# A change to a kernel

A Trainium2 kernel in raw Bass. Each change is traced through the code before it is run; then its result is given, and at the end why.

## The inputs

From the reference program:

~~~python
D_MODEL = 1024
BATCH = 1
SEQ = 256
DEPTH = 1
F32 = jnp.float32
RMS_EPS = 1e-6
N_ATTN_HEADS = 8
ATTN_HEAD_DIM = 64
ATTN_W = N_ATTN_HEADS * ATTN_HEAD_DIM
IDX_HEADS = 16
IDX_DIM = 32
IDX_Q = IDX_HEADS * IDX_DIM
TOPK_MAX = 256
Q_BLOCK = 64
N_BUCKETS = 32
MAX_DISTANCE = 128
RWKV_HEADS = 8
RWKV_HEAD = 64
RWKV_W = RWKV_HEADS * RWKV_HEAD
DECAY_LORA = 64
ICLR_LORA = 64
GATE_LORA = 128
RWKV_IN = 3 * RWKV_W + DECAY_LORA + ICLR_LORA + GATE_LORA
GN_EPS = 64e-5
RWKV_START = 3 * ATTN_W + IDX_Q + IDX_DIM + IDX_HEADS
N_IN = RWKV_START + RWKV_IN + 2 * D_MODEL
IN_SPLITS = (ATTN_W, 2 * ATTN_W, 3 * ATTN_W, 3 * ATTN_W + IDX_Q,
             3 * ATTN_W + IDX_Q + IDX_DIM, RWKV_START,
             RWKV_START + RWKV_IN, RWKV_START + RWKV_IN + D_MODEL)
RWKV_SPLITS = (RWKV_W, 2 * RWKV_W, 3 * RWKV_W, 3 * RWKV_W + DECAY_LORA,
               3 * RWKV_W + DECAY_LORA + ICLR_LORA)
N_EXPERTS = 64
N_GROUPS = 8
TOPK_GROUPS = 4
MOE_TOPK = 8
EXPERT_FF = 256
def setup_inputs(seed=0):
    out = dict(first_inputs(seed))
    for name, value in second_inputs(seed + 1).items():
        if name != "x":
            out[name + "_2"] = value
    return out
def setup_inputs(seed=0):
    import zlib
    import numpy as np
    out = dict(_drawn_inputs(seed))
    spreads = {}
    factors = {'k_k': 5.738,
     'k_a': 5.149,
     'lnx_g': 5.054,
     'lnx_b': 5.701,
     'ev_norm_2': 2.919,
     'diff_lq1_2': 8.0,
     'diff_subln_2': 5.138,
     'mla_g_cq_2': 8.0,
     'mla_g_ckv_2': 8.0,
     'od_norm_2': 6.136,
     'xa_norm_2': 8.0,
     'xa_mem_norm_2': 8.0,
     'final_norm_2': 2.819}
    for name, (base, spread) in spreads.items():
        noise = np.random.default_rng([zlib.crc32(name.encode()), seed]).standard_normal(out[name].shape)
        drawn = base * np.exp(spread * noise) if base else spread * noise
        out[name] = jnp.asarray(drawn.astype(out[name].dtype))
    for name, factor in factors.items():
        out[name] = (out[name] * factor).astype(out[name].dtype)
    return out
~~~

## The kernel

This version passes the check below. Parts that the changes do not touch are left out, as marked.

~~~python
import math
from contextlib import ExitStack
import numpy as np
import concourse.bass as bass
from concourse import mybir
F32 = mybir.dt.float32
FR = mybir.dt.float32r
I32 = mybir.dt.int32
ACT = mybir.ActivationFunctionType
ALU = mybir.AluOpType
AX = mybir.AxisListType
P = 128
S = 256
# ... lines 14 to 23 left out
NE = 64
# ... lines 25 to 133 left out
class Stage:
# ... lines 135 to 151 left out
    def sbuf(self, name, shape, dtype=F32):
        return self.ctx.enter_context(self.nc.sbuf_tensor(f"{self.name}_{name}", shape, dtype))
    def sem(self, name):
        sem = self.ctx.enter_context(self.nc.semaphore(f"{self.name}_{name}"))
# ... lines 156 to 167 left out
class Weights:
    def __init__(self, nc, ctx):
        self.slots = ctx.enter_context(nc.sbuf_tensor("weight_ring", [P, RING, SLOT], F32))
        self.landed = [ctx.enter_context(nc.semaphore(f"weights_landed_{i}")) for i in range(RING)]
# ... lines 172 to 180 left out
    def plan(self, stage, key, source, chunks, cols):
        self.index[key] = len(self.items)
        self.items.append((stage, source, chunks, cols))
    def view(self, key):
        n = self.index[key]
        _, _, chunks, cols = self.items[n]
        return self.slots[:, n % RING, 0:chunks * cols].rearrange("p (c n) -> p c n", c=chunks)
# ... lines 188 to 190 left out
    def load(self, sp, n):
        _, source, chunks, cols = self.items[n]
        if n >= RING:
            sp.wait_ge(self.filled, self.done_at[n - RING])
        dst = self.slots[:, n % RING, 0:chunks * cols].rearrange("p (c n) -> p c n", c=chunks)
# ... lines 196 to 207 left out
class Hybrid:
    def __init__(self, nc, dram, out):
# ... lines 210 to 212 left out
        self.psum = self.ctx.enter_context(nc.psum_tensor("psum", [P, 8, 512], F32))
# ... lines 214 to 219 left out
    def plan_weights(self):
# ... lines 221 to 251 left out
        def expert(s, h, name, how, chunks, cols):
# ... lines 253 to 257 left out
            w.plan("moe", (name, s, h), source, chunks, cols)
# ... lines 259 to 309 left out
    def products(self, name, units):
# ... lines 311 to 322 left out
        with Stage(nc, name) as st:
# ... lines 324 to 341 left out
            def halves(t, item):
                _, _, chunks, cols = w.items[w.index[items[item]]]
                return t[:, item % 2, 0:chunks * cols].rearrange("p (c n) -> p c n", c=chunks)
# ... lines 345 to 360 left out
            with nc.Block() as block:
                self.weight_loads(block, name)
                @block.tensor
                def _(pe):
                    for i, u in enumerate(units):
# ... lines 366 to 368 left out
                        bank, it = self.psum[:, i % BANKS, :], u["item"]
# ... lines 370 to 384 left out
                def drains(eng, who):
# ... lines 386 to 396 left out
                    for i, u in enumerate(units):
                        upto(u["item"] + 1)
                        if u["engine"] == who:
# ... lines 400 to 402 left out
                            u["drain"](eng, self.psum[:, i % BANKS, :], chain).then_inc(drained[who], 1)
# ... lines 404 to 409 left out
    def start(self):
        nc, d, w, ps = self.nc, self.dram, self.w, self.psum
# ... lines 412 to 414 left out
        self.ident = K("identity", [P, P])
        self.strict = K("strict_mask", [P, TT, S])
# ... lines 417 to 432 left out
        with Stage(nc, "start") as st:
# ... lines 434 to 437 left out
            m4, cols = st.sbuf("modulation_rows", [P, 512]), st.sbuf("modulation_columns", [P, 2, DC])
# ... lines 439 to 454 left out
            ones = self.strict[:, 0, P:S]
# ... lines 456 to 459 left out
            with nc.Block() as block:
                self.weight_loads(block, "mod1")
                @block.scalar
                def _(act):
                    act.dma_start(c1[:], d["c"][0].rearrange("(p c) -> p c", p=P)).then_inc(c_landed, 16)
                    act.dma_start(self.ident[:], d["c_ident"]).then_inc(ident_landed, 16)
# ... lines 466 to 470 left out
                    act.dma_start(self.strict[:], d["c_strict"]).then_inc(strict_landed, 16)
# ... lines 472 to 475 left out
                    nc.scalar.activation(stat[:, 7:8], self.ident[:, 0:1], ACT.Sqrt)
# ... lines 477 to 486 left out
                    for c in range(4, DC):
                        nc.scalar.activation(self.hT[:, c, :], self.hT[:, c, :], ACT.Identity, bias=cols[:, 0, c:c + 1],
                                             scale=cols[:, 1, c:c + 1]).then_inc(act_done, 1)
                    act.wait_ge(act_done, 4)
                @block.tensor
                def _(pe):
                    pe.wait_ge(ident_landed, 16)
                    pe.wait_ge(x_landed, 16 * TT)
                    for c in range(DC):
                        for t in range(TT):
                            o = (c % 2) * S + t * P
                            mm = nc.tensor.transpose(ps[:, c // 2, o:o + P], self.x[:, t, bass.DynSlice(c, P, DC)], self.ident[:, :])
# ... lines 499 to 509 left out
                    for v in range(2):
                        for half in range(2):
                            j = 2 * v + half
                            for c in range(DC):
                                mm = nc.tensor.matmul(ps[half * DH:(half + 1) * DH, 6, v * DC + c:v * DC + c + 1],
                                                      m4[:, bass.DynSlice(c, DH, DC)], self.ident[:, 32 * j:32 * j + 1],
# ... lines 516 to 518 left out
                    nc.tensor.transpose(ps[:, 7, 0:NCOL], rows[:, :], self.ident[0:NCOL, 0:NCOL]).then_inc(rows_turned, 1)
                @block.vector
                def _(dve):
                    v, ch = nc.vector, Chain(dve, steps)
                    dve.wait_ge(ident_landed, 16)
                    v.tensor_copy(self.pick[:], self.ident[0:12, 0:12].unsqueeze(2).to_broadcast([12, 12, 32])).then_inc(repeated, 1)
# ... lines 525 to 533 left out
                    for t in range(TT):
                        v.tensor_scalar(diag[:, t, :], self.ident[:], stat[:, 2 + t:3 + t], None, ALU.mult).then_inc(diag_made, 1)
# ... lines 536 to 546 left out
                    ch.step(v.tensor_copy(cols[:].rearrange("p v c -> p (v c)"), ps[:, 6, 0:2 * DC]))
                    v.scalar_tensor_tensor(out=cols[:, 1, :], in0=cols[:, 1, :], scalar=1.0, in1=gain[:], op0=ALU.add,
                                           op1=ALU.mult).then_inc(cols_made, 1)
                    dve.wait_ge(cols_made, 1)
                    for c in range(4):
                        ch.step(v.tensor_scalar(self.hT[:, c, :], self.hT[:, c, :], cols[:, 1, c:c + 1], cols[:, 0, c:c + 1],
# ... lines 553 to 556 left out
    def matvec(self, pe, key, bank, k):
# ... lines 558 to 560 left out
        for j in range(4):
            mm = nc.tensor.matmul(self.psum[32 * j:32 * j + 32, bank, :], self.c32[:, k, :], wv[:, 0, j * 512:(j + 1) * 512],
                                  start=(k == 0), stop=False, skip_group_check=True)
        if k == DC - 1:
            part = 0 if key[0] == "mod1" else 1 + key[1] // DC
            for j in range(4):
                mm = nc.tensor.matmul(self.psum[32 * j:32 * j + 32, bank, :], self.pick[:, 4 * part + j, :], self.brow[:, :],
# ... lines 568 to 577 left out
    def norm(self, name, x, dst, gain_dram, modulate=None, out_dram=None, tokens=None, normed=None, also=None):
        nc = self.nc
        with Stage(nc, name) as st:
# ... lines 581 to 584 left out
            landed, stored = st.sem("gain_landed"), st.sem("stored")
            half_sum, summed, rooted, ready, turned = (st.sem(s) for s in ("half_summed", "summed", "rooted", "ready", "turned"))
            drained, steps = {"act": st.sem("drained_by_act"), "dve": st.sem("drained_by_dve")}, st.sem("dve_steps")
            with nc.Block() as block:
                self.weight_loads(block, name)
                def drain(eng, who, copy):
                    for b in range(0 if who == "dve" else 1, 4, 2):
                        eng.wait_ge(turned, b + 1)
                        copy(dst[:, 2 * b:2 * b + 2, :],
                             self.psum[:, b, :].rearrange("p (c s) -> p c s", c=2)).then_inc(drained[who], 1)
                    eng.wait_ge(drained[who], 2)
                @block.scalar
                def _(act):
# ... lines 598 to 601 left out
                    nc.scalar.activation(stat[:, 7:8], self.ident[:, 0:1], ACT.Sqrt)
                    act.wait_ge(summed, 1)
                    nc.scalar.activation(stat[:, 2:4], stat[:, 0:2], ACT.Sqrt).then_inc(rooted, 1)
                    if out_dram is not None:
                        for t in range(TT):
                            act.wait_ge(ready, t + 1)
                            act.dma_start(out_dram[:, t, :], y[:, t, :]).then_inc(stored, 16)
                        act.wait_ge(stored, 16 * TT)
# ... lines 610 to 617 left out
                    dve.wait_ge(half_sum, 1)
                    nc.vector.tensor_scalar(stat[:, 0:2], stat[:, 0:2], 1.0 / D, 1e-6, ALU.mult, ALU.add).then_inc(summed, 1)
                    dve.wait_ge(summed, 1)
                    dve.wait_ge(landed, 16)
                    if modulate is not None:
                        ch.step(nc.vector.scalar_tensor_tensor(out=g[:], in0=modulate[1], scalar=1.0, in1=g[:],
                                                               op0=ALU.add, op1=ALU.mult))
                    self.inverse_root(dve, ch, rooted, 1, stat[:, 0:2], stat[:, 2:4], stat[:, 4:6])
                    for t in range(TT):
                        last = nc.vector.scalar_tensor_tensor(out=done[:, t, :], in0=x[:, t, :], scalar=stat[:, 2 + t:3 + t],
                                                              in1=g[:], op0=ALU.mult, op1=ALU.mult)
                        if modulate is not None:
                            ch.step(last)
                            last = nc.vector.tensor_tensor(y[:, t, :], y[:, t, :], modulate[0], ALU.add)
                        last.then_inc(ready, 1)
                    dve.wait_ge(ready, TT)
                    if dst is not None:
                        drain(dve, "dve", nc.vector.tensor_copy)
# ... lines 636 to 641 stand in the diff
                                for c in range(2):
                                    mm = nc.tensor.transpose(self.psum[:, b, c * S + t * P:c * S + (t + 1) * P],
# ... lines 644 to 649 stand in the diff
            g, stat, sq = st.sbuf("gain", [P, DC]), st.sbuf("stat", [P, 8]), st.sbuf("square", [P, TT, D])
            diag, factor = st.sbuf("diagonal", [P, TT, P]), st.sbuf("factor", [P, S])
            landed, summed, rooted, diag_made, turned, spread, steps, half_sum = (st.sem(s) for s in (
                "gain_landed", "summed", "rooted", "diagonal_made", "turned", "factors_spread", "dve_steps", "half_summed"))
            ones = self.strict[:, 0, P:S]
            with nc.Block() as block:
                self.weight_loads(block, name)
                @block.tensor
                def _(pe):
                    for c in range(DC):
                        for t in range(TT):
# ... lines 661 to 669 stand in the diff
                    nc.scalar.activation(sq[:, 1, :], x[:, 1, :], ACT.Square, accum_out=stat[:, 1:2]).then_inc(half_sum, 1)
                    nc.scalar.activation(stat[:, 7:8], self.ident[:, 0:1], ACT.Sqrt)
                    act.wait_ge(summed, 1)
                    nc.scalar.activation(stat[:, 2:4], stat[:, 0:2], ACT.Sqrt).then_inc(rooted, 1)
                @block.vector
                def _(dve):
                    v, ch = nc.vector, Chain(dve, steps)
                    ch.step(v.tensor_tensor_reduce(out=sq[:, 0, :], in0=x[:, 0, :], in1=x[:, 0, :], scale=1.0, scalar=0.0,
                                                   op0=ALU.mult, op1=ALU.add, accum_out=stat[:, 0:1]))
                    dve.wait_ge(half_sum, 1)
                    v.tensor_scalar(stat[:, 0:2], stat[:, 0:2], 1.0 / D, 1e-6, ALU.mult, ALU.add).then_inc(summed, 1)
                    dve.wait_ge(summed, 1)
                    self.inverse_root(dve, ch, rooted, 1, stat[:, 0:2], stat[:, 2:4], stat[:, 4:6])
                    for t in range(TT):
                        v.tensor_scalar(diag[:, t, :], self.ident[:], stat[:, 2 + t:3 + t], None, ALU.mult).then_inc(diag_made, 1)
                    dve.wait_ge(spread, 1)
                    ch.step(v.tensor_copy(factor[:], ps[:, 4, 0:S]))
                    dve.wait_ge(landed, 16)
# ... lines 688 to 694 left out
    def norm_twice(self, loads, early):
        nc, ps, d = self.nc, self.psum, self.dram
        x, dst = self.x, self.hT
        with Stage(nc, "ev_norm") as st:
            g, gc, ge = st.sbuf("gain", [P, D]), st.sbuf("gain_columns", [P, DC]), st.sbuf("even_gain_columns", [P, DC])
            y, sq, stat = st.sbuf("gained", [P, TT, D]), st.sbuf("square", [P, D]), st.sbuf("stat", [P, 16])
            sq2 = st.sbuf("square_by_dve", [P, D])
            diag, factor = st.sbuf("diagonal", [P, TT, P]), st.sbuf("factor", [P, S])
            (landed, columns_landed, summed, rooted, diag_made, turned, spread, steps, sums, gained, scaled, unit_made) = (
                st.sem(s) for s in ("gain_landed", "gain_columns_landed", "summed", "rooted", "diagonal_made", "turned",
                                    "factors_spread", "dve_steps", "sums_by_act", "gained", "tokens_scaled", "memory_kv_made"))
            unit_at = self.count_unit(6)
            ones = self.strict[:, 0, P:S]
            with nc.Block() as block:
                self.weight_loads(block, "ev_norm")
                @block.tensor
                def _(pe):
                    for c in range(DC):
                        for t in range(TT):
# ... lines 714 to 719 stand in the diff
                    self.memory_unit(pe, 6, 7)
                @block.scalar
                def _(act):
                    act.dma_start(g[:], d["final_g"].partition_broadcast(P)).then_inc(landed, 16)
                    act.dma_start(gc[:], d["final_g"].rearrange("(p c) -> p c", p=P)).then_inc(columns_landed, 16)
                    act.dma_start(ge[:], d["ev_norm_2"][0].rearrange("(p c) -> p c", p=P)).then_inc(columns_landed, 16)
                    for t in range(TT):
                        if t:
                            act.wait_ge(sums, t)
                        nc.scalar.activation(sq[:], x[:, t, :], ACT.Square, accum_out=stat[:, t:t + 1]).then_inc(sums, 1)
                    act.wait_ge(gained, 1)
                    act.wait_ge(sums, TT)
                    nc.scalar.activation(sq[:], y[:, 0, :], ACT.Square, accum_out=stat[:, 2:3]).then_inc(sums, 1)
                    nc.scalar.activation(stat[:, 15:16], self.ident[:, 0:1], ACT.Sqrt)
                    act.wait_ge(summed, 1)
                    nc.scalar.activation(stat[:, 4:8], stat[:, 0:4], ACT.Sqrt).then_inc(rooted, 1)
                    for dst_, src in loads:
# ... lines 737 to 745 left out
                def _(dve):
# ... lines 747 to 760 left out
                    for t in range(TT):
                        v.tensor_scalar(diag[:, t, :], self.ident[:], stat[:, 6 + t:7 + t], None, ALU.mult).then_inc(diag_made, 1)
# ... lines 763 to 772 left out
    def to_features(self, key, item_chunks, actT, nk, m0, dst, engine, first=True, last=True, func=None, cols=P):
        nc = self.nc
        def mms(bank, wv, xT):
            return [(bank[0:cols, j * S:(j + 1) * S],
                     [(wv[:, k, m * cols:(m + 1) * cols], xT[:, k, :]) for k in range(nk)])
                    for j, m in enumerate(m0)]
        def drain(eng, bank, chain):
            src = bank[0:cols, 0:len(m0) * S].rearrange("p (c s) -> p c s", c=len(m0))
# ... lines 781 to 784 left out
    def to_tokens(self, key, actT, nk, c0, ncols, dst, engine, first=True, last=True):
# ... lines 786 to 818 left out
    def rwkv(self):
        nc = self.nc
        with ExitStack() as keep, ExitStack() as projected:
# ... lines 822 to 825 left out
            def T(name, shape):
                return keep.enter_context(nc.sbuf_tensor("rw_" + name, shape, F32))
# ... lines 828 to 839 left out
    def rwkv_prepare(self, z, gate, bonus, A, B, K, R, V, pend):
        nc, col = self.nc, self.column
        SC = [P, 4, S]
        with Stage(nc, "rwprep") as st:
# ... lines 844 to 853 left out
            with nc.Block() as block:
                self.weight_loads(block, "mod2")
                @block.vector
                def _(dve):
# ... lines 858 to 890 left out
                    ch.step(v.scalar_tensor_tensor(out=A[:], in0=A[:], scalar=-1.0, in1=pprev[:], op0=ALU.mult, op1=ALU.mult))
                    ch.step(v.tensor_tensor(B[:], B[:], pinv[:], ALU.mult))
                    ch.step(v.tensor_tensor(K[:], K[:], pinv[:], ALU.mult))
                    ch.step(v.tensor_tensor(R[:], r, pp[:], ALU.mult))
                    ch.step(v.tensor_copy(pend[:], pp[:, :, C - 1:S:C]))
                    dve.wait_ge(pe_go, 5)
                    for b in range(2):
                        last = v.tensor_tensor(bonus[:, 2 * b:2 * b + 2, :],
                                               self.psum[:, 6 + b, :].rearrange("p (c s) -> p c s", c=2),
                                               V[:, 2 * b:2 * b + 2, :], ALU.mult)
                        ch.step(last)
                @block.tensor
                def _(pe):
                    ps = self.psum
                    def lora(lo, hi, w0, src_chunk, b0, src=None):
                        for m in range(4):
                            rhs = z[lo:hi, src_chunk, 1:S + 1]
                            mm = nc.tensor.matmul(ps[:, b0 + m // 2, (m % 2) * S:(m % 2 + 1) * S],
# ... lines 909 to 919 stand in the diff
                                              t1[:, c, :], start=True, stop=True)
                    mm.then_inc(pe_go, 1)
                    pe.wait_ge(act_go, 1)
                    for k in range(DC):
                        self.matvec(pe, ("mod2", k), 0, k)
                    pe.wait_ge(to_pe, 2)
                    pe.wait_ge(act_go, 3)
                    for c in range(4):
                        mm = nc.tensor.matmul(ps[:, 6 + c // 2, (c % 2) * S:(c % 2 + 1) * S], self.blockones[:, :],
                                              t1[:, c, :], start=True, stop=True)
                    mm.then_inc(pe_go, 1)
                    for k in range(DC):
                        self.matvec(pe, ("mod2", DC + k), 1, k)
                @block.scalar
                def _(act):
                    a = nc.scalar
                    chs = 0
                    act.wait_ge(dve_go, 1)
# ... lines 938 to 940 left out
                    for m in range(4):
                        i1 = a.activation(decay[:, m, :], self.psum[:, m // 2, (m % 2) * S:(m % 2 + 1) * S],
# ... lines 943 to 945 left out
                    for m in range(4):
                        i1 = a.activation(iclr[:, m, :], self.psum[:, 2 + m // 2, (m % 2) * S:(m % 2 + 1) * S],
# ... lines 948 to 950 left out
                    for b in range(2):
                        a.activation(gate[:, 2 * b:2 * b + 2, :],
                                     self.psum[:, 4 + b, :].rearrange("p (c s) -> p c s", c=2), ACT.Copy)
                    act.wait_ge(pe_go, 4)
                    for b in range(2):
                        i1 = a.activation(t1[:, 2 * b:2 * b + 2, :],
                                          self.psum[:, 6 + b, :].rearrange("p (c s) -> p c s", c=2), ACT.Sqrt)
# ... lines 958 to 963 left out
                    a.activation(self.mod_rows[:, 0, :], self.psum[:, 0, :], ACT.Copy).then_inc(rows_copied, 1)
                    act.wait_ge(w.filled, base + 2 * DC)
                    a.activation(self.mod_rows[:, 1, :], self.psum[:, 1, :], ACT.Copy).then_inc(rows_copied, 1)
                    act.wait_ge(rows_copied, 2)
    def rwkv_chunks(self, head, B, K, V, BK, pend, gate, bonus, yT):
        nc = self.nc
        W = QH * DH
        with Stage(nc, "rwchunk") as st:
# ... lines 972 to 975 left out
            ps = self.psum
# ... lines 977 to 986 left out
            with nc.Block() as block:
                self.weight_loads(block, "rwchunk1")
                @block.tensor
                def _(pe):
# ... lines 991 to 1004 left out
                    def tokens(n):
# ... lines 1006 to 1008 left out
                        for c in range(4):
                            mm = nc.tensor.transpose(ps[:, 6 + n % 2, c * P:(c + 1) * P], (B, K, V)[i][:, c, q * P:(q + 1) * P],
                                                     self.ident[:, :])
# ... lines 1012 to 1046 left out
            with ExitStack() as scope, nc.Block() as block:
# ... lines 1048 to 1050 left out
                def product(b, a, x, sem):
                    for h in range(QH):
                        for lo in (0, C):
                            rows = slice(lo, lo + C)
# ... lines 1055 to 1057 left out
                def _(pe):
                    for q in range(2):
                        pe.wait_ge(xt_made, q + 1)
                        for h in range(QH):
                            for lo in (0, C):
                                rows = slice(lo, lo + C)
# ... lines 1064 to 1091 left out
                def _(dve):
# ... lines 1093 to 1095 left out
                    ch.step(v.tensor_tensor(eye[:], self.ident[:, 0:C], self.ident[:, C:P], ALU.add))
# ... lines 1097 to 1119 left out
            with Stage(nc, "rwseq") as s2:
# ... lines 1121 to 1123 left out
                with nc.Block() as block:
                    self.weight_loads(block, "rwseq")
                    @block.tensor
                    def _(pe):
# ... lines 1128 to 1135 left out
                        def value(n, h):
                            return H(of(tok, 2, n), h)
                        def S_(h):
                            at = h % 2 * DH
                            return H(state[at:at + DH, :], h // 2)
                        def free(n, kind):
                            if n == NC:
                                return
                            if kind == 3 and n >= 2:
                                pe.wait_ge(act_d, n - 1)
                            for i in range(QH):
                                h = i if kind else i % 4 * 2 + i // 4
                                a, x = ((H(of(pairs, 0, n), place(h)), value(n, h)), None,
                                        (H(of(tok, 1, n), h), value(n, h)), (value(n, h), H(of(pairs, 2, n), place(h))))[kind]
                                mm = nc.tensor.matmul(out(n, kind, h), a, x, start=(h < 2), stop=False, skip_group_check=True)
                            mm.then_inc(free_parts, 1)
                        for kind in (0, 2, 3):
                            free(0, kind)
# ... lines 1154 to 1159 stand in the diff
                                mm = nc.tensor.matmul(out(n, 0, h), head(0, h, t0, t1_), S_(h), start=False, stop=True, skip_group_check=True)
                            mm.then_inc(pe_done, 1)
                            for h in range(QH):
# ... lines 1163 to 1168 stand in the diff
                                                      H(rhs[lo:lo + C, :], i), start=True, stop=True)
                            mm.then_inc(pe_done, 1)
                            free(n + 1, 0)
                            free(n + 1, 2)
                            pe.wait_ge(dve_d, 4 * n + 3)
                            for h in range(QH):
                                mm = nc.tensor.matmul(out(n, 2, h), H(of(tok, 0, n), h), H(sa[lo:lo + C, :], place(h)), start=False,
                                                      stop=True, skip_group_check=True)
                            mm.then_inc(pe_done, 1)
                            pe.wait_ge(state_part, n + 1)
                            for h in range(QH):
                                mm = nc.tensor.matmul(out(n, 3, h), H(sa[lo:lo + C, :], place(h)), H(of(pairs, 1, n), place(h)),
                                                      start=False, stop=True, skip_group_check=True)
                            mm.then_inc(pe_done, 1)
                            free(n + 1, 3)
                    @block.vector
                    def _(dve):
# ... lines 1186 to 1209 left out
        with Stage(nc, "rwgn") as s2:
# ... lines 1211 to 1213 left out
            ps = self.psum
            with nc.Block() as block:
# ... lines 1216 to 1218 left out
                def _(pe):
                    for c in range(4):
                        mm = nc.tensor.matmul(ps[:, c // 2, (c % 2) * S:(c % 2 + 1) * S], self.blockones[:, :], yT[:, c, :],
                                              start=True, stop=True)
                    mm.then_inc(pe2, 1)
                    def widen(i):
                        if i >= 4:
                            pe.wait_ge(kept, i - 3)
                        nc.tensor.matmul(ps[:, 4 + i % 4, :], choose[:, i % 4, :], self.mod_rows[:, i // 4, :], start=True,
                                         stop=True).then_inc(widened, 1)
                    pe.wait_ge(chosen, 1)
                    for i in range(4):
                        widen(i)
                    pe.wait_ge(dve2, 1)
                    for c in range(4):
                        mm = nc.tensor.matmul(ps[:, 2 + c // 2, (c % 2) * S:(c % 2 + 1) * S], self.blockones[:, :], sq[:, c, :],
                                              start=True, stop=True)
# ... lines 1236 to 1241 stand in the diff
                    dve.wait_ge(pe2, 1)
                    for b in range(2):
                        ch.step(v.scalar_tensor_tensor(out=yT[:, 2 * b:2 * b + 2, :].rearrange("p c s -> p (c s)"),
                                                       in0=ps[:, b, :], scalar=-1.0 / DH,
                                                       in1=yT[:, 2 * b:2 * b + 2, :].rearrange("p c s -> p (c s)"),
                                                       op0=ALU.mult, op1=ALU.add))
                    v.tensor_tensor(sq[:], yT[:], yT[:], ALU.mult).then_inc(dve2, 1)
                    dve.wait_ge(pe2, 2)
                    for b in range(2):
                        last = v.tensor_scalar(mean[:, 2 * b:2 * b + 2, :].rearrange("p c s -> p (c s)"), ps[:, 2 + b, :],
                                               1.0 / DH, 64e-5, ALU.mult, ALU.add)
                        ch.step(last) if b == 0 else last.then_inc(dve2, 1)
                    dve.wait_ge(act2, 1)
                    ch.step(v.reciprocal(mean[:], mean[:]))
                    ch.step(v.tensor_tensor(yT[:], yT[:], mean[:], ALU.mult))
                    for c in range(4):
                        ch.step(v.tensor_scalar(yT[:, c, :], yT[:, c, :], self.column("lnx_g", c), self.column("lnx_b", c),
# ... lines 1259 to 1262 left out
                def _(act):
                    nc.scalar.activation(choose[:], self.ident[:, 0:P:32].unsqueeze(2).to_broadcast([P, 4, P]),
# ... lines 1265 to 1276 left out
    def attend(self, name, units, scale, ns=1, neg_lam=None):
        nc, ps = self.nc, self.psum
        n = len(units)
        with Stage(nc, name) as st:
            logit = st.sbuf("logits", [P, 2, ns * TT, S])
            prob = st.sbuf("probs", [P, 2, ns * TT, S])
            pT = st.sbuf("probs_T", [P, 2, TT, S])
            nmax, rsum, rinv = (st.sbuf(x, [P, 2, ns * TT]) for x in ("neg_max", "row_sum", "row_inv"))
            scored, maxed, exped, normed, turned, copied, valued, stored = (st.sem(x) for x in (
                "scored", "maxed", "exped", "normed", "turned", "copied", "valued", "stored"))
            steps = st.sem("dve_steps")
            with nc.Block() as block:
                self.weight_loads(block, name)
                @block.tensor
                def _(pe):
                    for i in range(-1, n + 2):
                        if i + 1 < n:
                            if i >= 1:
                                pe.wait_ge(maxed, i)
                            b0 = (i + 1) % 2 * ns
                            for out, pairs in units[i + 1]["scores"]([ps[:, b0 + s, :] for s in range(ns)]):
                                for j, (a, b) in enumerate(pairs):
                                    mm = nc.tensor.matmul(out, a, b, start=(j == 0), stop=(j == len(pairs) - 1))
# ... lines 1300 to 1305 stand in the diff
                            for kt in range(TT):
                                for t in range(TT):
                                    mm = nc.tensor.transpose(ps[:, 4 + u % 2, kt * S + t * P:kt * S + (t + 1) * P],
                                                             prob[:, u % 2, t, kt * P:(kt + 1) * P], self.ident[:, :])
                            mm.then_inc(turned, 1)
                        if i >= 2:
                            u = i - 2
                            pe.wait_ge(copied, u + 1)
                            if u >= 2:
                                pe.wait_ge(stored, u - 1)
                            for out, pairs in units[u]["values"](ps[:, 6 + u % 2, :], pT[:, u % 2]):
                                for j, (a, b) in enumerate(pairs):
                                    mm = nc.tensor.matmul(out, a, b, start=(j == 0), stop=(j == len(pairs) - 1))
                            mm.then_inc(valued, 1)
                @block.vector
                def _(dve):
                    v, ch = nc.vector, Chain(dve, steps)
                    for i in range(n + 2):
                        if i < n:
# ... lines 1325 to 1328 left out
                            for s in range(ns):
                                src = ps[:, b * ns + s, :].rearrange("p (t k) -> p t k", t=TT)
# ... lines 1331 to 1337 left out
                        if 1 <= i <= n:
# ... lines 1339 to 1342 left out
                            inv = rinv[:, b, :].unsqueeze(2).to_broadcast([P, ns * TT, S])
                            last = v.tensor_tensor(prob[:, b], prob[:, b], inv, ALU.mult)
                            if ns == 2:
# ... lines 1346 to 1349 left out
                        if i >= 2:
# ... lines 1351 to 1353 left out
                            v.tensor_copy(dst, src).then_inc(stored, 1)
                    dve.wait_ge(stored, n)
                @block.scalar
                def _(act):
                    for i in range(n + 1):
                        if i < n:
# ... lines 1360 to 1363 left out
                            for t in range(ns * TT):
# ... lines 1365 to 1374 left out
    def sparse_attention(self):
        nc, ps = self.nc, self.psum
# ... lines 1377 to 1379 left out
        with Stage(nc, "dsa_keep") as keep:
            bias = keep.sbuf("bias", [P, QH, TT, S])
            with Stage(nc, "dsa") as st:
# ... lines 1383 to 1387 left out
                vals, vout, stored, landed = st.sem("bias_values"), st.sem("bias_out"), st.sem("stored"), st.sem("landed")
# ... lines 1389 to 1395 left out
                with nc.Block() as block:
# ... lines 1397 to 1422 left out
                    def _(act):
                        act.wait_ge(vout, 1)
                        act.dma_start(rows, brow[:]).then_inc(stored, 16)
                        act.wait_ge(stored, 16)
# ... lines 1427 to 1515 left out
    def moe(self):
        nc, ps, w, d = self.nc, self.psum, self.w, self.dram
# ... lines 1518 to 1520 left out
        with Stage(nc, "moe") as st:
# ... lines 1522 to 1538 left out
            order, cols, over = st.sbuf("order_key", [NE, NE]), st.sbuf("expert_columns", [NE, 12]), st.sbuf("over", [NE, NE])
            own, ownm, shift = st.sbuf("owner", [NE, COLS]), st.sbuf("further_owner", [NE, COLS]), st.sbuf("further_shift", [NE, P])
            edges, edge = posT[:, 0:3 * NE].rearrange("p (j e) -> p j e", j=3), st.sbuf("row_edges", [P, 3, NE])
            tokens_of, order_of, place_of, slots_of, over_of, more_of, start_of, end_of, row_of, further_row_of, shift_of, wide_of = (
                cols[:, i:i + 1] for i in range(12))
# ... lines 1544 to 1573 left out
            stored = [st.sem(f"block_out_{i}_stored") for i in range(3)]
# ... lines 1575 to 1602 left out
            strict, ones = self.strict[:, 0, 0:P], self.strict[:, 0, P:S]
# ... lines 1604 to 1635 left out
            with nc.Block() as block:
                self.weight_loads(block, "moe")
                @block.tensor
                def _(pe):
# ... lines 1640 to 1648 left out
                    nc.tensor.matmul(ps[:, 7, 0:NE], strict, mask[:, 0, :], start=True, stop=True)
                    nc.tensor.matmul(ps[:, 7, NE:2 * NE], ones, mask[:, 0, :], start=True, stop=False)
                    nc.tensor.matmul(ps[:, 7, NE:2 * NE], self.strict[:, 1, P:S], mask[:, 1, :], start=False, stop=True)
# ... lines 1652 to 1705 left out
                    def turn(s):
# ... lines 1707 to 1711 left out
                        for c in range(EC):
                            mm = nc.tensor.transpose(ps[:, 2 + s % 2 * 5, c * P:(c + 1) * P], gu[:, s % 2, bass.DynSlice(c, P, EC)], self.ident[:, :])
# ... lines 1714 to 1731 left out
                    for t in range(TT):
                        mm = nc.tensor.transpose(ps[0:NE, 7, t * P:(t + 1) * P], pos[:, t, :], self.ident[:, :])
# ... lines 1734 to 1738 left out
                    nc.tensor.matmul(ps[0:NE, 2, 0:1], self.strict[0:NE, 0, 0:NE], more_of, start=True, stop=True).then_inc(start_found, 1)
# ... lines 1740 to 1747 left out
                    for i in range(NBLK + 1):
# ... lines 1749 to 1764 left out
                        elif i in TURN:
                            pe.wait_ge(xg_made, DC * (group(i) + 2))
                            for j in range(2):
                                for t in range(TT):
                                    o = j * S + t * P
                                    mm = nc.tensor.transpose(ps[:, 3, o:o + P], h2[:, t, bass.DynSlice(2 * TURN.index(i) + j, P, DC)],
                                                             self.ident[:, :])
# ... lines 1772 to 1778 left out
                def _(act):
# ... lines 1780 to 1813 left out
                    def store(s):
                        act.wait_ge(ob_made, s + 1)
                        for half in range(2):
                            act.dma_start(rows[FIRST_ROW[s]:FIRST_ROW[s] + CAP, half * 512:(half + 1) * 512],
                                          ob[half * CAP:(half + 1) * CAP, s % 3, :]).then_inc(stored[s % 3], 16)
# ... lines 1819 to 1860 left out
                def _(dve):
# ... lines 1862 to 1913 left out
                    ch.step(v.tensor_scalar(cols[0:FIXED, 2:3], tab[3][0:FIXED, 8:9], 1 / 16, WIDE + 0.5, ALU.mult, ALU.add))
# ... lines 1915 to 1928 left out
                    ch.step(v.tensor_scalar(cols[:, 6:8], cols[:, 6:8], float(MORE), None, ALU.add))
# ... lines 1930 to 1951 left out
                    def row_edges():
# ... lines 1953 to 1956 left out
                        for j, column in enumerate((slots_of, row_of, further_row_of)):
                            v.tensor_scalar(edges[:, j, :], self.ident[0:NE, 0:NE], column, None, ALU.mult).then_inc(edges_made, 1)
# ... lines 1959 to 1969 left out
                    for i in range(NBLK + 1):
# ... lines 1971 to 1975 left out
                        if i >= 1:
                            s = i - 1
                            dve.wait_ge(w.filled, down_at[s])
                            if s >= 3:
                                dve.wait_ge(stored[s % 3], 32 * (s // 3))
                            for half in range(2):
                                at_half = slice(half * CAP, (half + 1) * CAP)
# ... lines 1983 to 2016 left out
                        elif i == 20:
                            self.inverse_root(dve, ch, mem_rooted, 1, mstat[:, 0:2], mstat[:, 2:4], mstat[:, 4:6])
                            for t in range(TT):
                                v.tensor_scalar(mdiag[:, t, :], self.ident[:], mstat[:, 2 + t:3 + t], None,
# ... lines 2021 to 2042 left out
                def _(pool):
# ... lines 2044 to 2048 left out
                    for j in range(3):
                        pool.wait_ge(stored[j], 32 * ((NBLK - j + 2) // 3))
# ... lines 2051 to 2056 left out
    def memory_unit(self, pe, j, bank):
        nc, w, ps = self.nc, self.w, self.psum
# ... lines 2059 to 2068 left out
    def memory_unit_out(self, act, j, bank, filled_at, made):
        act.wait_ge(self.w.filled, filled_at)
        dst = self.mkT[:, 2 * j:2 * j + 2, :] if j < 4 else self.mv[:, :, (j - 4) * 256:(j - 3) * 256]
        self.nc.scalar.activation(dst, self.psum[:, bank, :].rearrange("p (c s) -> p c s", c=2), ACT.Copy).then_inc(made, 1)
# ... lines 2073 to 2083 left out
    def unit(self, key, groups, dst, src_view, engine, first=True, last=True, scale=None, func=None):
# ... lines 2085 to 2092 left out
    def rope(self, v, ch, src, dst, tmp, cos, sin):
        lo, hi = slice(0, 32), slice(32, 64)
        ix = (slice(None),) * (len(src.shape) - 1)
# ... lines 2096 to 2109 left out
    def even_mixer(self):
        nc, ps, d = self.nc, self.psum, self.dram
        QR, QN = 192, 128
        with Stage(nc, "evmix") as outer, Stage(nc, "even") as top:
# ... lines 2114 to 2137 left out
            with Stage(nc, "mlan") as st:
# ... lines 2139 to 2144 left out
                with nc.Block() as block:
# ... lines 2146 to 2187 left out
                    def _(pe):
                        self.memory_unit(pe, 7, 7)
                        pe.wait_ge(ready, 1)
                        for t in range(TT):
                            for c in range(2):
                                nc.tensor.transpose(ps[:, 0, c * S + t * P:c * S + (t + 1) * P], cq[:, t, c * P:(c + 1) * P], self.ident[:, :])
                            nc.tensor.transpose(ps[:, 1, t * P:(t + 1) * P], ckr[:, t, 0:P], self.ident[:, :])
                            mm = nc.tensor.transpose(ps[0:DH, 2, t * P:(t + 1) * P], kr[:, t, :], self.ident[:, :])
# ... lines 2196 to 2219 left out
                with nc.Block() as block:
# ... lines 2221 to 2233 left out
                    def _(pe):
                        for t in range(TT):
                            pe.wait_ge(r3, t + 1)
                            for h in range(4):
                                o = (h % 2) * S + t * P
                                mm = nc.tensor.transpose(ps[0:DH, h // 2, o:o + P], out[:, t, h, :], self.ident[:, :])
                        mm.then_inc(t3, 1)
            with Stage(nc, "diffo") as st:
# ... lines 2242 to 2254 left out
                self.attend("diff", units, DH ** -0.5, ns=2, neg_lam=lam[:, 0:1])
# ... lines 2256 to 2258 left out
                with nc.Block() as block:
# ... lines 2260 to 2277 left out
                    def _(pe):
                        pe.wait_ge(ready, 1)
                        for h in range(4):
                            for t in range(TT):
                                o = (h % 2) * S + t * P
                                mm = nc.tensor.transpose(ps[:, h // 2, o:o + P], od[:, t, h * P:(h + 1) * P], self.ident[:, :])
# ... lines 2284 to 2296 left out
    def odd_mixer(self):
        nc, ps = self.nc, self.psum
        NH = 16
        with Stage(nc, "odmix") as outer, Stage(nc, "odd") as top:
# ... lines 2301 to 2317 left out
            with Stage(nc, "sb") as st:
                ln, sp, pr = (st.sbuf(x, [P, 2, 2, TT * S]) for x in ("ln", "softplus", "prob"))
                zm = st.sbuf("z_masked", [P, 3, 2, TT * S])
                scored, lned, spd, summed, argd, exped, valued, stored, steps, asteps, cl, made = (st.sem(x) for x in (
                    "scored", "ln_done", "softplus_done", "summed", "arg_done", "exped", "valued", "stored", "steps", "act_steps",
                    "const_landed", "const_made"))
                flat = lambda t: t[:].rearrange("p t s -> p (t s)").unsqueeze(1).to_broadcast([P, 2, TT * S])
                with nc.Block() as block:
                    self.weight_loads(block, "sb")
                    @block.tensor
                    def _(pe):
                        def scores(u):
                            if u >= 2:
                                pe.wait_ge(spd, u - 1)
                            for h in range(2):
                                lo = DH * h
                                for kt in range(TT):
                                    mm = nc.tensor.matmul(ps[:, 2 * (u % 2) + h, kt * S:(kt + 1) * S],
                                                          kT[lo:lo + DH, u, kt * P:(kt + 1) * P], qT[lo:lo + DH, u, :],
                                                          start=True, stop=True)
                            mm.then_inc(scored, 1)
                        scores(0)
                        scores(1)
# ... lines 2341 to 2346 stand in the diff
                                    pe.wait_ge(cl, 16)
                                else:
                                    pe.wait_ge(argd, u)
                                for h in range(2):
                                    s, b = sp[:, u % 2, h, :], ps[:, 4 + h, :]
                                    nc.tensor.matmul(b[:, 0:S], later[:, :], s[:, 0:S], start=True, stop=False)
                                    nc.tensor.matmul(b[:, 0:S], ones[:, :], s[:, S:2 * S], start=False, stop=True)
                                    mm = nc.tensor.matmul(b[:, S:2 * S], later[:, :], s[:, S:2 * S], start=True, stop=True)
                                mm.then_inc(summed, 1)
                            if i + 1 < NU:
                                scores(i + 1)
                            if i >= 2:
                                u = i - 2
                                pe.wait_ge(exped, u + 1)
                                if u >= 2:
                                    pe.wait_ge(stored, u - 1)
                                for h in range(2):
                                    lo = DH * h
# ... lines 2365 to 2390 left out
                    def _(dve):
                        v, ch = nc.vector, Chain(dve, steps)
                        v.memset(ones[:], 1.0).then_inc(made, 1)
                        ch.step(v.tensor_scalar(outside[:], self.strict[:], -1.0, BIG, ALU.add, ALU.mult))
                        for i in range(NU + 2):
                            if i < NU:
# ... lines 2397 to 2405 left out
                                v.tensor_tensor(sp[:, b], sp[:, b], flat(self.strict), ALU.mult).then_inc(spd, 1)
# ... lines 2407 to 2410 left out
                            if i >= 2:
                                u = i - 2
                                dve.wait_ge(valued, u + 1)
                                v.tensor_copy(oT[:, u, :], ps[:, 6 + u % 2, 0:S]).then_inc(stored, 1)
                        dve.wait_ge(stored, NU)
# ... lines 2416 to 2447 left out
    def mlp(self, i):
        nc, ps, w = self.nc, self.psum, self.w
# ... lines 2450 to 2546 left out
~~~

## The check

Each version is built for the chip and then run in the instruction-level simulator with its race detector on. The run must end, and the outputs must be finite and agree with the reference within bounds. A version can fail by a data race, a semaphore race, a deadlock, NaN or inf, wrong values, a read of memory that it has not written, or a refusal by the build. The simulator fills memory that was never written with NaN and refuses most reads of bytes that still belong to an earlier tile.

## Change 1, to the kernel above

~~~diff
--- before.py
+++ after.py
@@ -636,6 +636,7 @@
                 if dst is not None:
                     @block.tensor
                     def _(pe):
+                        self.hold(5, 22)
                         for t in range(TT):
                             pe.wait_ge(ready, t + 1)
                             for b in range(4):
@@ -644,6 +645,9 @@
                                                              y[:, t, bass.DynSlice(2 * b + c, P, DC)], self.ident[:, :])
                                 if t == TT - 1:
                                     mm.then_inc(turned, 1)
+    def hold(self, bank, n):
+        for _ in range(n):
+            self.nc.tensor.matmul(self.psum[:, bank, 0:S], self.ident[:, :], self.strict[:, 0, :], start=True, stop=True)
     def norm_features(self, name, x, dst, gain_dram):
         nc, ps = self.nc, self.psum
         with Stage(nc, name) as st:
@@ -661,9 +665,11 @@
                             o = (c % 2) * S + t * P
                             mm = nc.tensor.transpose(ps[:, c // 2, o:o + P], x[:, t, bass.DynSlice(c, P, DC)], self.ident[:, :])
                     mm.then_inc(turned, 1)
+                    self.hold(5, 5)
                     pe.wait_ge(diag_made, 2)
                     nc.tensor.matmul(ps[:, 4, 0:S], ones, diag[:].rearrange("p t q -> p (t q)"), start=True,
                                      stop=True).then_inc(spread, 1)
+                    self.hold(5, 8)
                 @block.scalar
                 def _(act):
                     act.dma_start(g[:], gain_dram.rearrange("(p c) -> p c", p=P)).then_inc(landed, 16)
@@ -714,6 +720,7 @@
                             o = (c % 2) * S + t * P
                             mm = nc.tensor.transpose(ps[:, c // 2, o:o + P], x[:, t, bass.DynSlice(c, P, DC)], self.ident[:, :])
                     mm.then_inc(turned, 1)
+                    self.hold(5, 16)
                     pe.wait_ge(diag_made, 2)
                     nc.tensor.matmul(ps[:, 4, 0:S], ones, diag[:].rearrange("p t q -> p (t q)"), start=True,
                                      stop=True).then_inc(spread, 1)
@@ -909,11 +916,13 @@
                                                   self.wsmall[lo:hi, w0 + m * P:w0 + (m + 1) * P], rhs,
                                                   start=True, stop=True)
                         mm.then_inc(pe_go, 1)
+                    self.hold(7, 10)
                     pe.wait_ge(self.later_landed, 16 * self.n_later)
                     pe.wait_ge(act_steps, 2)
                     lora(0, DH, 0, 12, 0)
                     lora(DH, P, 512, 12, 2)
                     lora(0, P, 1024, 13, 4)
+                    self.hold(7, 6)
                     pe.wait_ge(to_pe, 1)
                     for c in range(4):
                         mm = nc.tensor.matmul(ps[:, 6 + c // 2, (c % 2) * S:(c % 2 + 1) * S], self.blockones[:, :],
@@ -1154,6 +1163,7 @@
                         for n in range(NC):
                             t0, t1_ = n * C, (n + 1) * C
                             lo = low(n)
+                            self.hold(3, 1)
                             pe.wait_ge(dve_d, 4 * n + 1)
                             pe.wait_ge(free_parts, 3 * n + 3)
                             for h in range(QH):
@@ -1163,6 +1173,7 @@
                                 mm = nc.tensor.matmul(out(n, 3, h), S_(h), head(3, h, t0, t1_), start=False, stop=False,
                                                       skip_group_check=True)
                             mm.then_inc(state_part, 1)
+                            self.hold(3, 1)
                             pe.wait_ge(dve_d, 4 * n + 2)
                             for i in range(QH):
                                 mm = nc.tensor.matmul(H(ps[lo:lo + C, 2, :], i), H(XT[lo:lo + C, n // 2, :], i),
@@ -1236,6 +1247,7 @@
                     mm.then_inc(pe2, 1)
                     for i in range(4, 8):
                         widen(i)
+                    self.hold(0, 20)
                 @block.vector
                 def _(dve):
                     v, ch = nc.vector, Chain(dve, st2)
@@ -1300,6 +1312,12 @@
                             mm.then_inc(scored, 1)
                         if 1 <= i <= n:
                             u = i - 1
+                            if ns == 1:
+                                self.hold(2, 3)
+                            else:
+                                if i >= 4:
+                                    pe.wait_ge(stored, i - 3)
+                                self.hold(6 + i % 2, 7)
                             pe.wait_ge(normed, u + 1)
                             if u >= 2:
                                 pe.wait_ge(copied, u - 1)
@@ -2341,6 +2359,9 @@
                         for i in range(1, NU + 2):
                             if i <= NU:
                                 u = i - 1
+                                if i >= 4:
+                                    pe.wait_ge(stored, i - 3)
+                                self.hold(6 + i % 2, 16 if u == 0 else 6)
                                 pe.wait_ge(spd, u + 1)
                                 if u == 0:
                                     pe.wait_ge(made, 1)
~~~

### Trace

1. The hunks in order.
 - `norm`: `self.hold(5, 22)` opens the PE program, on bank 5, columns 0:256.
 - New method `hold(bank, n)`: n matmuls with `start=True, stop=True`, from `self.ident` and `self.strict[:, 0, :]`, no semaphore.
 - `norm_features`: `hold(5, 5)` before the `diag_made` wait, `hold(5, 8)` after `spread`.
 - `norm_twice`: `hold(5, 16)` before `diag_made`.
 - `rwkv_prepare`: `hold(7, 10)` before `later_landed`, `hold(7, 6)` before `to_pe`.
 - `rwseq`: `hold(3, 1)` twice per chunk.
 - `rwgn`: `hold(0, 20)` at the end of PE.
 - `attend`: `hold(2, 3)` for ns 1; otherwise a wait on `stored` and `hold(6 + i % 2, 7)`.
 - `sb`: a wait on `stored` and `hold(6 + i % 2, 16 or 6)`.

2. Operand legality. `self.ident[:, :]` is [128,128] and `self.strict[:, 0, :]` is [128,256], so the output is [128,256] fp32, 1 KiB in one 2 KiB bank. The start partition is 0 throughout. Could the dtypes disagree? `start` and `norm_features` already multiply `ones`, a slice of `strict`, by the F32 `diag`, and `start` multiplies F32 `m4` by a slice of `ident`. Both constants therefore pair with F32. SBUF does not grow.

3. Are the constants loaded before the first hold? Both come from `K(...)` and are kept on `self`. `start` loads them with `ident_landed` and `strict_landed`. Its PE waits on `ident_landed`; the wait for `strict_landed` is in lines left out, but `ones` is consumed in that stage. All holds are in later stages, and no printed line writes either constant afterwards.

4. `norm`. PE transposes go to `self.psum[:, b, ...]` with b from 0 to 3, and the drains read `2 * b` feature pairs from banks 0 to 3. Bank 5 has no other printed access. The holds come before `wait_ge(ready, t + 1)` and add no increment, so `turned` keeps its counts 1 to 4.

5. `norm_features` and `norm_twice`. Transposes use `c // 2`, banks 0 to 3; the spread matmul uses bank 4, read by `v.tensor_copy(factor[:], ps[:, 4, 0:S])`. `memory_unit(pe, 6, 7)` uses bank 7. Bank 5 is separate. The 8 trailing holds of `norm_features` signal nothing. Could they meet a later reader of bank 5? A later reader waits on a later matmul, and the Trainium skill's TensorE page says MATMULs start and complete in program order, so that increment covers the holds.

6. `rwkv_prepare`. The lora calls take b0 = 0, 2, 4, so banks 0 to 5. The blockones matmuls write `6 + c // 2`, banks 6 and 7, and come after both holds. ACT reads `6 + b` only after `pe_go` 4, and DVE only after `pe_go` 5. Both follow matmuls issued after the holds. The blockones matmuls use `start=True`, so no hold value survives in what is read. The open matvec groups on banks 0 and 1 begin later and are in other banks.

7. `rwseq`, bank 3. Does any open accumulation live there? The function `out(n, kind, h)` is in lines left out. What can be derived: the solve uses `ps[lo:lo + C, 2, :]`. Kind 0 multiplies by `S_(h)`, whose row tile is `h % 2 * DH`; different row tiles of one tiling mode may not write one bank and quadrant unordered, and the order 0,2,4,6,1,3,5,7 with `start=(h < 2)` also points to two banks by parity.
 Kind 2: `free(n + 1, 2)` is issued before the closing matmuls of `out(n, 2, h)`, and its `start` would clear their bits in one bank, so two banks. Kind 3: `free(n, 3)` waits on `act_d` n - 1 from n = 2, which is double buffering, two banks. That makes 1 + 2 + 2 + 2 = 7 banks, leaving exactly one spare. That the spare is bank 3 is not printed, but nothing printed contradicts it. Two holds per chunk there touch nobody else's group if so.

8. `rwseq` order. For n = 0 the hold follows `free(0, 3)` and precedes `wait_ge(dve_d, 1)`; the second precedes `wait_ge(dve_d, 2)`. `state_part` stays on its own last matmul. No count changes.

9. `rwgn`, bank 0. The first blockones matmuls fill banks 0 and 1; DVE reads `in0=ps[:, b, :]` under `ch.step`, then increments `dve2` with the squaring. PE passed `pe.wait_ge(dve2, 1)` before the variance matmuls, hence before the holds. Is DVE's read of bank 0 finished by then? The squaring reads the `yT` those steps wrote, after the chain, so yes. Later DVE reads are `ps[:, 2 + b, :]`; the widened rows are in banks 4 to 7. This closes.

10. `attend`, ns 1. Score banks are `(i + 1) % 2`, so 0 and 1; probabilities turn in 4 and 5; values in 6 and 7. Bank 2 is free.

11. `attend`, ns 2. Scores take 0 to 3, so the hold goes to a value bank. Trip i = 1: bank 7, untouched so far. i = 2: bank 6, then values(0) writes bank 6 later in the same trip. i = 3: bank 7, then values(1). i = 4: bank 6 holds values(0), whose drain raises `stored` to 1; the new wait is `stored >= 1`. i = n: the bank holds unit n - 4, with wait n - 3. At i = n + 1 there is no hold. Does a hold overwrite a value not yet read? The previous tenant is always unit i - 4, drained at `stored` = i - 3, exactly the wait. The values group then restarts the bank.

12. Deadlock in step 11's wait? `stored` i - 3 comes from DVE trip i - 2, which needs `valued` i - 3, posted in PE trip i - 2, and scores of unit i - 2, issued earlier. For i = 4 that is DVE trip 2 and PE trip 2. PE has already passed both, so no cycle forms.

13. `sb`. Values for u = i - 2 go to `6 + u % 2`, read by `v.tensor_copy(oT[:, u, :], ps[:, 6 + u % 2, 0:S])`. Scores use banks 0 to 3, and sums use 4 and 5. The hold at i = 1 is bank 7, i = 2 bank 6, i = 3 bank 7, all before a first tenant. At i = 4, `stored >= 1` covers unit 0 in bank 6. At i = NU, `stored >= NU - 3` covers unit NU - 4. DVE trip i - 2 depends on sums and values of PE trip i - 2 at most, already issued. At u = 0 the 16 holds precede `made` and `cl`, which guard `ones` and `later`; the hold reads neither.

14. Weighing. Every hold with visible bank use falls on an unused bank or on one whose last reader is waited for. The riskiest new access is the value-bank hold in `attend` and `sb`, closed by `pe.wait_ge(stored, i - 3)`. The remaining uncertainty is bank 3 in `rwseq`, where the count of seven occupied banks fits a spare. The forecast is that the version passes.

Verdict before the run: it passes the check (chance of passing: 90 in 100).

### Result

The version passed the check. It also gave the right result on a Trainium2 chip.

## Why change 1 passed

A near version failed with a data race:

~~~text
PsumBankConflict: PSUM bank conflict (core 0): DVE READ(psum) and the earlier PE WRITE(psum) both use PSUM bank 6, partitions 0-31, and nothing orders them: the earlier instruction is PE instruction #5890 and engine DVE is only synchronized with PE instructions through #5883.
Prior Instruction I-14287 :  PE Matmult out=[dt.float32@psum_set+3328:[[4096, 128], [1, 256]]] in=[dt.float32@strict_mask_set:[[512, 128], [1, 256]], dt.float32@identity_set:[[128, 128], [1, 128]]] start_tensor_calc=True stop_tensor_calc=True tile_size=(128, 128) tile_position=(0, 0) 
[cut]
~~~

From that version to this one:

~~~diff
--- before.py
+++ after.py
@@ -646,7 +646,7 @@
                                 if t == TT - 1:
                                     mm.then_inc(turned, 1)
-    def hold(self, bank, n, cols=slice(0, S)):
+    def hold(self, bank, n):
         for _ in range(n):
-            self.nc.tensor.matmul(self.psum[:, bank, cols], self.ident[:, :], self.strict[:, 0, :], start=True, stop=True)
+            self.nc.tensor.matmul(self.psum[:, bank, 0:S], self.ident[:, :], self.strict[:, 0, :], start=True, stop=True)
     def norm_features(self, name, x, dst, gain_dram):
         nc, ps = self.nc, self.psum
@@ -1316,5 +1316,7 @@
                                 self.hold(2, 3)
                             else:
-                                self.hold(6, 7, slice(S, 2 * S))
+                                if i >= 4:
+                                    pe.wait_ge(stored, i - 3)
+                                self.hold(6 + i % 2, 7)
                             pe.wait_ge(normed, u + 1)
                             if u >= 2:
@@ -2358,5 +2360,7 @@
                             if i <= NU:
                                 u = i - 1
-                                self.hold(6, 16 if u == 0 else 6, slice(S, 2 * S))
+                                if i >= 4:
+                                    pe.wait_ge(stored, i - 3)
+                                self.hold(6 + i % 2, 16 if u == 0 else 6)
                                 pe.wait_ge(spd, u + 1)
                                 if u == 0:
~~~

The easiest place to break is the hold on a value bank in `attend` and `sb`, because DVE still drains those banks. The rule comes from the Trainium skill's PSUM page and matches the message: two engines may not be on one bank and quadrant unordered, even at disjoint columns.

The near version put every such hold in bank 6, columns `slice(S, 2 * S)`, with no wait. The message's offset 3328 is 6 × 512 + 256, exactly that slice. DVE was reading bank 6, ordered with PE only through #5883, while the hold is #5890. That gap of seven likely points to the ns 2 `attend`, with `self.hold(6, 7, slice(S, 2 * S))`; the message does not name the stage.

This version uses `self.hold(6 + i % 2, 7)` behind `pe.wait_ge(stored, i - 3)`. The bank's last tenant at trip i is unit i - 4, whose DVE copy brings `stored` to i - 3. The unit that DVE may still be draining, i - 3, sits in the other bank. Unit i - 2 enters the held bank later in the same PE trip, after the holds, and its `valued` increment covers them. Before i = 4 the bank has had no tenant in that stage. `sb` follows the same count. The wait cannot hang: `stored` i - 3 needs only PE work of earlier trips.

The trace in hindsight. Steps 11 and 12 decided it, and step 13 repeats the count for `sb`: the tenant is unit i - 4, the wait is i - 3, and nothing it needs is issued later. Step 7 rested on the left-out `out(n, kind, h)`: its "7 banks" and the spare bank 3 were inferred, and the order with `free(n + 1, 2)` could also be met by different partitions through `low(n)`. The pass settles for the checker that the bank 3 holds collide with nothing and spoil no result, but not the bank map itself. Step 3 left the wait on `strict_landed` unseen; the pass settles that too. The chip run gave the right result.

To carry over. When filler matmuls are added to a PSUM bank that another engine drains, disjoint columns do not protect them: find the bank's last tenant at each trip and check that PE waits for that tenant's drain, and that the wait needs no later PE work.
